# A change to a kernel

A Trainium2 kernel in Tile. Each change is traced through the code before it is run; then its result is given, and at the end why.

## The inputs

From the reference program:

~~~python
D_MODEL = 1024
BATCH = 1
SEQ = 256
DEPTH = 1
N_META = 16
BLOCK = 128
PAD_FRONT = BLOCK - N_META
N_HEADS = 8
QK_NOPE = 64
QK_ROPE = 32
V_DIM = 64
Q_LORA = 256
KV_LORA = 128
ROPE_THETA = 10000.0
ATTN_SCALE = (QK_NOPE + QK_ROPE) ** -0.5
ATTN_WIDTH = N_HEADS * V_DIM
CONV_DIM = 512
CONV_GROUPS = 8
CONV_W = 3
MIX_WIDTH = ATTN_WIDTH + CONV_DIM
IN_COLS = Q_LORA + KV_LORA + QK_ROPE + 3 * CONV_DIM
SPLITS = [Q_LORA, Q_LORA + KV_LORA, Q_LORA + KV_LORA + QK_ROPE,
          Q_LORA + KV_LORA + QK_ROPE + CONV_DIM, Q_LORA + KV_LORA + QK_ROPE + 2 * CONV_DIM]
N_GROUPS = 4
EXPERTS_PER_GROUP = 8
N_EXPERTS = N_GROUPS * EXPERTS_PER_GROUP
TOP_K = 2
D_FF = 256
EPS = 1e-6
NEG_INF = -1e30
LRU_WIDTH = D_MODEL
LRU_BLOCKS = 16
LRU_BLOCK_W = LRU_WIDTH // LRU_BLOCKS
LRU_C = 8.0
CONV_W_2 = 4
ATT_HEADS = 16
ATT_HEAD_DIM = 64
ATT_WIDTH = ATT_HEADS * ATT_HEAD_DIM
Q_BLOCK = 128
D_FF_2 = 4 * D_MODEL
PLE_DIM = 256
NORM_EPS = 1e-6
IN_WIDTH = sum(IN_SPLITS)
def setup_inputs(seed=0):
    out = dict(first_inputs(seed))
    for name, value in second_inputs(seed + 1).items():
        if name != "x":
            out[name + "_2"] = value
    return out
def setup_inputs(seed=0):
    import zlib
    import numpy as np
    out = dict(_drawn_inputs(seed))
    spreads = {}
    factors = {'b_group_router': 4.257,
     'b_expert_router': 2.755,
     'norm_mix_g_2': 7.537,
     'conv_b_2': 3.743,
     'b_rgate_2': 31.076,
     'b_igate_2': 23.48,
     'norm_mlp_g_2': 16.132,
     'norm_ple_g_2': 200.0,
     'norm_final_g_2': 22.251,
     'p_2': 8.426,
     'w_ple_gate_2': 18.304,
     'w_ple_2': 8.485}
    for name, (base, spread) in spreads.items():
        noise = np.random.default_rng([zlib.crc32(name.encode()), seed]).standard_normal(out[name].shape)
        drawn = base * np.exp(spread * noise) if base else spread * noise
        out[name] = __import__('jax').numpy.asarray(drawn.astype(out[name].dtype))
    for name, factor in factors.items():
        out[name] = (out[name] * factor).astype(out[name].dtype)
    return out
~~~

## The kernel

This version passes the check below. Parts that the changes do not touch are left out, as marked.

~~~python
from contextlib import ExitStack
from itertools import chain as chain_iter, zip_longest
import concourse.bass as bass
import concourse.tile as tile
from concourse import mybir
F32 = mybir.dt.float32
F32R = mybir.dt.float32r
BF16 = mybir.dt.bfloat16
I32 = mybir.dt.int32
ACTF = mybir.ActivationFunctionType
ALU = mybir.AluOpType
AX = mybir.AxisListType
# ... lines 13 to 15 left out
T = 256
# ... lines 17 to 20 left out
NE = 128 // C
NG = 32 // NE
def body(tc, I, out):
# ... lines 24 to 28 left out
    small = ctx.enter_context(tc.tile_pool(name="small", bufs=4))
    w_a = ctx.enter_context(tc.tile_pool(name="w_a", bufs=5))
    psum = ctx.enter_context(tc.tile_pool(name="psum", bufs=8, space=PSUM))
    def bank(name="ps"):
        return psum.tile([128, 512], F32, tag="ps", name=name)
# ... lines 34 to 75 left out
    def rsqrt_steps(ms, eng=dve):
        p, n = ms.shape
        t = small.tile([p, 4 * n], F32, tag=f"rs{p}_{n}", name="rs")
# ... lines 79 to 103 left out
    def rsqrt(ms, eng=dve):
        y, steps = rsqrt_steps(ms, eng)
        for _ in steps:
            pass
        return y
    def gain():
        r = []
        for hf in range(2):
# ... lines 112 to 115 left out
            r.append(ps)
        return r
    class Weights:
# ... lines 119 to 125 left out
        def add(self, src, pattern=None, **kw):
# ... lines 127 to 129 left out
            self.todo.append(split)
# ... lines 131 to 140 left out
        def half(self, ap):
            w = self.slot().rearrange("p (c f) -> p c f", c=4)
            nc.sync.dma_start(w, ap.rearrange("(c p) f -> p c f", p=128))
            for c in range(2):
                self.add(w[:, 2 * c:2 * c + 2, :], "p (c f) -> p c f", c=2)
        def split(self):
            t = self.hlpool.tile([128, 2, 1024], F32R, tag="hl", name="hl", bufs=3)
            hl, los = self.todo.pop(0)([t[:, 0, :], t[:, 1, :]])
            self.done.append(hl)
# ... lines 150 to 154 left out
        def next(self, flush=True):
            while self.todo and len(self.done) <= self.ahead:
                self.split()
            if flush:
                self.flush()
            return self.done.pop(0)
# ... lines 161 to 164 left out
    class Late:
        def __init__(self):
            self.q = []
        def add(self, f, delay=1):
            self.q.append((delay, f))
        def step(self):
            q, self.q = self.q, []
            for d, f in q:
                if d > 1:
                    self.q.append((d - 1, f))
                    continue
                g = f() if callable(f) else f
                if g is not None and next(g, self) is not self:
                    self.q.append((1, g))
# ... lines 179 to 181 left out
    def copy_hi(hi, lo, src, g=None, eng=dve):
        if g is None:
            act.copy(hi, src)
# ... lines 185 to 193 left out
    def phase1(pk, pe_, pq, pc, ph, pa, pools, w_g, w_i):
# ... lines 195 to 236 left out
        def conv_tiles(hf):
            tiles = []
            for c0 in (928, 1440, 416):
# ... lines 240 to 242 left out
                tiles.append(w)
# ... lines 244 to 256 left out
        W.todo.append(split_ukv)
# ... lines 258 to 267 left out
        for c in range(2):
            W.todo.append(lambda hl, c=c: split_uq(hl, c))
# ... lines 270 to 290 left out
        def vectors(row, n, dst):
            ps = bank("vT")
            pe.transpose(ps[:, 0:n], row, ident[0:n, 0:n])
            act.copy(dst, ps[:, 0:n])
# ... lines 295 to 306 left out
        for j in (0, 2, 1):
# ... lines 308 to 310 left out
            if j == 0:
                pe.transpose(pst[7][:, 288:296], grow, ident[0:8, 0:8])
                act.copy(gT, pst[7][:, 288:296])
# ... lines 314 to 336 left out
        def proj(w, t0, n, ps, rows=False):
            mm24(ps, lambda k, c: w[k][:, c, :], lambda k, c: hnT[k][:, c, t0:t0 + n], rows)
        class TokenSums:
            def __init__(self, n, last, toks, beside=None):
                self.n, self.last, self.toks, self.beside = n, last, toks, beside
# ... lines 342 to 345 left out
            def sum(self, j):
                if j == 0:
                    self.ps = self.beside.ps[:, 4:8] if self.beside else bank("psn")
                for k, (t0, w) in enumerate(self.toks):
                    pe.matmul(self.ps[0:w, k:k + 1], lhsT=self.sq[j][:, t0:t0 + w], rhs=ones_n[self.n],
                              start=j == 0 and k == 0 and not self.beside, stop=j == self.last, skip_group_check=True)
# ... lines 352 to 383 left out
        def piece(t0, n, ps):
            w = W.next(False)
# ... lines 386 to 419 left out
        def fill(n=1):
            for _ in range(n):
                next(filler, None)
        nkv, nq = TokenSums(128, 0, TOKS), TokenSums(256, 1, ((0, 128), (128, 128)))
        pckv = bank("pckv")[:, 0:TP]
        proj(W.next(), 0, TP, pckv, True)
# ... lines 426 to 431 left out
        proj(W.next(), 0, TP, pkpe)
# ... lines 433 to 436 left out
        for j in range(2):
            pcq = bank("pcq")[:, 0:T]
            proj(W.next(), NM, T, pcq)
# ... lines 440 to 450 left out
        act.copy(kr, pkpe[0:64, :])
        dve.tensor_tensor(kr, kr, rbT[0:64, :], op=ALU.mult)
        fill()
        for i in range(2):
            act.copy(xres[:, i, :].rearrange("t (c p) -> t c p", c=8), xn[:, i, :].rearrange("t (p c) -> t c p", c=8))
# ... lines 456 to 466 left out
        act.copy(fb, fbp)
# ... lines 468 to 474 left out
        ukv = W.next()
        pool.tensor_copy(kT[64:96, 6:8, :], t1.unsqueeze(1).to_broadcast([32, 2, TP]))
        for j in range(4):
            ps = bank("pk")[:, 0:TP]
            mm3(ps, [u[:, 128 * j:128 * j + 128] for u in ukv], ckv, True, True)
            for k in range(2):
                hs = slice(64 * k, 64 * k + 64)
                dve.tensor_tensor(kT[0:64, 2 * j + k, :], ps[hs, :], fb[hs, :], op=ALU.mult)
# ... lines 483 to 487 left out
        for j, (_, n) in enumerate(TOKS):
# ... lines 489 to 496 left out
        uq = [W.next(), W.next()]
# ... lines 498 to 506 left out
        for j in range(2):
# ... lines 508 to 512 left out
            for h in range(4):
                hs = slice(32 * h, 32 * h + 32)
                (pool if h % 2 else dve).tensor_tensor(qT[64:96, 4 * j + h, :], q1[hs, :], q2[hs, :], op=ALU.add)
            for i in range(2):
                ps = uqmm(128 * (2 * j + i))
                act.copy(qT[0:64, 4 * j + 2 * i, :], ps[0:64, :])
                act.copy(qT[0:64, 4 * j + 2 * i + 1, :], ps[64:128, :])
# ... lines 520 to 523 left out
        def scores(h):
# ... lines 525 to 527 left out
            for i in range(2):
# ... lines 529 to 532 left out
                sc.append(ps)
# ... lines 534 to 548 left out
        def turn(h):
# ... lines 550 to 557 left out
            act.copy(pta, p1[:, 0:384])
            act.copy(ptm, p2[0:16, 0:T])
            pts[h] = pta, ptm
        def values(h):
# ... lines 562 to 574 left out
            if h % 2 == 1:
                j = h // 2
                los.append(copy_hi(mrg[1][:, 0, j, :], mrg[1][:, 1, j, :], pso[0][:, 0:T], vT[:, 19 + j:20 + j]))
# ... lines 578 to 587 left out
        def out_mm(half, n, w, ps, i, hf):
            mm3(ps[i][hf], [mrg[half][:, k, n, 128 * i:128 * i + 128] for k in range(2)],
# ... lines 590 to 598 left out
        for n in range(4):
            w = W.next()
# ... lines 601 to 610 left out
        for n in range(2):
            w = W.next()
# ... lines 613 to 638 left out
        def evacuate(i, hf):
            cs = hsl[hf]
            dve.scalar_tensor_tensor(mix[:, i, cs], pm[i][hf], fa[:, i:i + 1], mix[:, i, cs], op0=ALU.mult, op1=ALU.add)
            act.activation(pm[i][hf], mix[:, i, cs], ACTF.Square, scale=1.0 / 32, accum_out=ss[:, i, hf:hf + 1])
            pool.tensor_tensor(my[:, i, :].rearrange("t (c p) -> t p c", c=8)[:, 64 * hf:64 * hf + 64, :],
                               mix[:, i, cs].rearrange("t (p c) -> t p c", c=8),
                               gpost[:, cs].rearrange("t (p c) -> t p c", c=8), op=ALU.mult)
        def add_mixed(i):
            for hf, cs in enumerate(hsl):
                dve.scalar_tensor_tensor(xres[:, i, cs], my[:, i, cs], ys[i], xres[:, i, cs], op0=ALU.mult, op1=ALU.add)
                act.activation(mix[:, i, cs], xres[:, i, cs], ACTF.Square, scale=1.0 / 32, accum_out=ss2[:, i, hf:hf + 1])
# ... lines 650 to 652 left out
            return hn2T[:, c, 128 * i:128 * i + 128], xps[i][c // 4][:, 128 * (c % 4):128 * (c % 4) + 128], gfT[:, c:c + 1]
        def factor():
            m = small.tile([128, 2], F32, tag="mr", name="mr", bufs=1)
            dve.tensor_tensor(m, ss2[:, :, 0], ss2[:, :, 1], op=ALU.add)
            y, g = rsqrt_steps(m)
            yield y
            for _ in g:
                yield y
        w = [W.next(), W.next()]
        lgp = bank("lgp")[:, 0:72].rearrange("p (i e) -> p i e", i=2)
        for i in range(2):
            for hf in range(2):
                for n in range(2):
                    out_mm(1, 2 + n, w[n], pm, i, hf)
                if i and hf:
                    for _ in range(4):
                        next(chains[0])
                evacuate(i, hf)
        for i in range(2):
            xps[i] = [bank("xps") for _ in range(2)]
            to_features(xps, xres, i, ident, True)
        mixed = chain_iter(add_mixed(0), add_mixed(1))
        for _ in chains[0]:
            next(chains[1], None)
        next(mixed)
        for _ in chains[1]:
            pass
        to_features(xps, my, 0, dg[0], False)
        to_features(xps, my, 1, dg[1], False)
        for _ in mixed:
            pass
        times_gain(hn2T[:, 0:4, 0:128], xps[0][0], 0)
        for i, c in [(0, 4), (0, 5), (0, 6), (0, 7), (1, 0), (1, 1), (1, 2), (1, 3)]:
            d, p, g = token_chunk(i, c)
            act.activation(d, p, ACTF.Copy, scale=g)
        for _ in range(12):
            pe.matmul(lgp.rearrange("p i e -> p (i e)")[:, 0:64], lhsT=identb, rhs=identb[:, 0:64], start=True, stop=True)
        for k, r in enumerate(factor()):
            if k in (1, 3, 5, 7):
                d, p, g = token_chunk(1, 4 + k // 2)
                dve.tensor_scalar(d, p, g, None, op0=ALU.mult)
        for i in range(2):
            for c in range(8):
                pe.matmul(lgp[:, i, :], lhsT=hn2T[:, c, 128 * i:128 * i + 128], rhs=rw[:, c, :],
                          start=c == 0, stop=c == 7)
        return hn2T, lgp, r
    def moe(px, pools, hn2T, lgp, r, w_b):
        W = Weights(pools, None)
        def xcol(ps, b, i):
            return ps[b % 4][:, 256 * (b // 4) + 128 * i:256 * (b // 4) + 128 * i + 128]
        def half(name, dt=F32):
            return px.tile([128, 512], dt, tag="half", name=name, bufs=1)
        def load_up(aps, cuts=(0, 8)):
            ws = [W.slot().rearrange("p (c f) -> p c f", c=8) for _ in aps]
            for a, b in zip(cuts, cuts[1:]):
                for w, ap in zip(ws, aps):
                    nc.sync.dma_start(w[:, a:b, :], ap.rearrange("(p c) f -> p c f", c=8)[:, a:b, :])
            return ws
        def load_down(aps, cuts=(0, D)):
            ws = [W.slot().rearrange("p (c f) -> p c f", c=2) for _ in aps]
            for a, b in zip(cuts, cuts[1:]):
                for w, ap in zip(ws, aps):
                    nc.sync.dma_start(w[:, :, a:b], ap.rearrange("(p c) f -> p c f", c=2)[:, :, a:b])
            return ws
        parts = (0, 512, 768, D)
        def load_group(g):
            cut = ((0, 4, 8), parts) if g == NG - 1 else ((0, 8), (0, D))
            ap = [[I[nm][0, NE * g + j] for j in range(NE)] for nm in ("w_gate", "w_up", "w_down")]
            if g == 0:
                *gate, shg, shu, last = load_up(ap[0][:-1] + [I["w_sh_gate"][0], I["w_sh_up"][0]] + ap[0][-1:])
                return (shg, shu), ([gate + [last], load_up(ap[1])], load_down(ap[2]))
            return [load_up(ap[0]), load_up(ap[1], cut[0])], load_down(ap[2], cut[1])
        (shg, shu), g0 = load_group(0)
        groups = [g0]
        hv = [xres[:, i, :].rearrange("t (c p) -> t c p", c=8) for i in range(2)]
        shd = W.slot().rearrange("p (c f) -> p c f", c=2)
        nc.sync.dma_start(shd, I["w_sh_down"][0].rearrange("(c p) f -> p c f", c=2))
        groups += [load_group(g) for g in range(1, NG // 2)]
        psh = [[bank("psh")[:, 0:T] for _ in range(2)] for _ in range(2)]
        def shared_up(k, j, c0=0, c1=8):
            for c in range(c0, c1):
                pe.matmul(psh[k][j], lhsT=(shg, shu)[k][:, c, 128 * j:128 * j + 128], rhs=hn2T[:, c, :],
                          start=c == 0, stop=c == 7)
        shared_up(0, 0)
        def st(n, name):
            return px.tile([128, 2, n], F32, tag=f"st{n}", name=name, bufs=6)
        def by_group(a):
            return a.rearrange("p i (g e) -> p i g e", g=4)
        temps = half("temps")
        lg = temps[:, 0:72].rearrange("p (i e) -> p i e", i=2)
        for i in range(2):
            dve.scalar_tensor_tensor(lg[:, i, :], lgp[:, i, :], r[:, i:i + 1], rb, op0=ALU.mult, op1=ALU.add)
        def first_max(val, m, eq, k, oh):
            sh = list(val.shape)
            def bc(a):
                return a.unsqueeze(len(sh) - 1).to_broadcast(sh)
            rmp = ramp[:, 0:sh[-1]].unsqueeze(1)
            if len(sh) == 4:
                rmp = rmp.unsqueeze(1)
            dve.reduce_max(m, val, axis=AX.X)
            yield
            dve.tensor_tensor(eq, val, bc(m), op=ALU.is_equal)
            yield
            dve.tensor_tensor(eq, eq, rmp.to_broadcast(sh), op=ALU.mult)
            yield
            dve.reduce_max(k, eq, axis=AX.X)
            yield
            dve.tensor_tensor(oh, eq, bc(k), op=ALU.is_equal)
            yield
        el = by_group(lg[:, :, 4:36])
        m1, m2, kx = [st(4, nm) for nm in ("m1", "m2", "kx")]
        el2, eq, oh1, oh2 = [temps[:, 72 + 64 * k:136 + 64 * k].rearrange("p (i e) -> p i e", i=2) for k in range(4)]
        gm, gk, geq, ge, ohg = px.tile([128, 2], F32, name="gm"), px.tile([128, 2], F32, name="gk"), st(4, "geq"), \
            st(4, "ge"), st(4, "ohg")
        def experts():
            yield from first_max(el, m1, by_group(eq), kx, by_group(oh1))
            dve.scalar_tensor_tensor(by_group(el2), by_group(oh1), NEG, el, op0=ALU.mult, op1=ALU.add)
            yield
            yield from first_max(by_group(el2), m2, by_group(eq), kx, by_group(oh2))
            dve.tensor_tensor(eq, oh1, oh2, op=ALU.add)
            yield
        def best_group():
            gv = lg[:, :, 0:4]
            yield from first_max(gv, gm, geq, gk, ohg)
            dve.tensor_tensor(ge, gv, gm.unsqueeze(2).to_broadcast([128, 2, 4]), op=ALU.subtract)
            act.activation(ge, ge, ACTF.Exp)
            yield
        for _ in zip_longest(experts(), best_group()):
            pass
        og = ohg.unsqueeze(3).to_broadcast([128, 2, 4, 8])
        ohb = px.tile([128, 2, 32], BF16, name="ohb")
        dve.tensor_tensor(by_group(ohb), by_group(eq), og, op=ALU.mult)
        rkp = bank("rkp")[:, 0:64].rearrange("p (i e) -> p i e", i=2)
        pe.matmul(rkp[:, 0, :], lhsT=ltb, rhs=ohb[:, 0, :], start=True, stop=True)
        pe.matmul(rkp[:, 1, :], lhsT=onesb, rhs=ohb[:, 0, :], start=True, stop=False)
        pe.matmul(rkp[:, 1, :], lhsT=ltb, rhs=ohb[:, 1, :], start=False, stop=True)
        e2 = px.tile([128, 2], F32, name="e2")
        dve.tensor_tensor(m2, m2, m1, op=ALU.subtract)
        act.activation(m2, m2, ACTF.Exp)
        rk = px.tile([128, 2, 32], F32, name="rk")
        dve.scalar_tensor_tensor(rk, rkp, 1.0, ohb, op0=ALU.add, op1=ALU.mult)
        def dispatch(g):
            S = px.tile([128, 2, 128], F32, tag="S", name="S", bufs=1)
            es = slice(NE * g, NE * g + NE)
            dve.tensor_tensor(S.rearrange("p i (e c) -> p i e c", e=NE),
                              rk[:, :, es].unsqueeze(3).to_broadcast([128, 2, NE, C]),
                              slot1.unsqueeze(1).unsqueeze(1).to_broadcast([128, 2, NE, C]), op=ALU.is_equal)
            return S
        def gather(S):
            xg = px.tile([128, 8, 128], F32, tag="xg", name="xg", bufs=1)
            for hf in range(2):
                ps = bank("xgp")
# ... lines 805 to 815 stand in the diff
        dve.reciprocal(gw, gw)
        dve.tensor_tensor(m2, m2, ohg, op=ALU.mult)
        dve.reduce_sum(e2, m2, axis=AX.X)
        dve.tensor_scalar(w1, e2, 1.0, None, op0=ALU.add)
        dve.reciprocal(w1, w1)
        dve.tensor_tensor(w1, w1, gw, op=ALU.mult)
        dve.tensor_tensor(e2, w1, e2, op=ALU.mult)
        cw = px.tile([128, 2, 32], F32, name="cw")
        for a, b in ((oh1, w1), (oh2, e2)):
            dve.tensor_tensor(a, a, b.unsqueeze(2).to_broadcast([128, 2, 32]), op=ALU.mult)
        dve.tensor_tensor(oh1, oh1, oh2, op=ALU.add)
        dve.tensor_tensor(by_group(cw), by_group(oh1), og, op=ALU.mult)
        cwo = px.tile([128, 2, 32], F32, name="cwo")
        dve.scalar_tensor_tensor(cwo, rk, float(C), cw, op0=ALU.is_gt, op1=ALU.mult)
        for i in range(2):
            dve.tensor_scalar(cwo[:, i, :], cwo[:, i, :], r[:, i:i + 1], None, op0=ALU.mult)
        def slots(S):
            ps = bank("stp")
            for i in range(2):
                pe.transpose(ps[:, 128 * i:128 * i + 128], S[:, i, :], ident)
            for i in range(2):
                pe.matmul(ps[:, 256:256 + NE], lhsT=S[:, i, :], rhs=cw[:, i, NE * g:NE * g + NE],
                          start=i == 0, stop=i == 1)
            for i in range(2):
                pe.matmul(ps[:, 256 + NE:257 + NE], lhsT=S[:, i, :], rhs=r[:, i:i + 1], start=i == 0, stop=i == 1)
            ST = px.tile([128, T], F32 if g < NG - 1 else F32R, tag="ST", name="ST", bufs=1)
            act.copy(ST, ps[:, 0:T])
            cs = small.tile([128, NE + 2], F32, tag="cws", name="cws")
            dve.tensor_tensor(cs[:, 0:NE], ps[:, 256:256 + NE], qmask, op=ALU.mult)
            dve.reduce_sum(cs[:, NE:NE + 1], cs[:, 0:NE], axis=AX.X)
            rs = cs[:, NE + 1:NE + 2]
            dve.tensor_copy(rs, ps[:, 256 + NE:257 + NE])
            dve.tensor_tensor(cs[:, NE:NE + 1], cs[:, NE:NE + 1], rs, op=ALU.mult)
            return ST, cs[:, NE:NE + 1], rs
        def gemm1(ws, xg, ps, c0=0, c1=8):
            for c in range(c0, c1):
                for j in range(NE):
                    pe.matmul(ps[C * j:C * j + C, :], lhsT=xg[:, c, C * j:C * j + C],
                              rhs=ws[j][:, c, :], start=c == 0, stop=c == 7, tile_position=(0, C * j))
        xps = []
        def x_features(k):
            xps.append(bank("xT"))
# ... lines 858 to 867 stand in the diff
                pe.transpose(ps[:, c, :], hv[:, c, :], ident)
            hidT = px.tile([128, 2, 128], F32, tag="hidT", name="hidT", bufs=1)
            act.copy(hidT, ps)
            return hidT
        def gemm2(wd, hidT, a, b):
            ps = bank("py")[:, 0:b - a]
            cs = slice(a, b)
            for c in range(2):
                for j in range(NE):
                    pe.matmul(ps[C * j:C * j + C, :], lhsT=hidT[:, c, C * j:C * j + C], rhs=wd[j][:, c, cs],
                              start=c == 0, stop=c == 1, tile_position=(0, C * j))
            return ps
        def acc(i, a, b):
            return yacc[i][a // 512][:, a % 512:a % 512 + b - a]
        def scatter(ST, y, a, b):
            for k, part in enumerate(y):
                for i in range(2):
                    pe.matmul(acc(i, a, b), lhsT=ST[:, 128 * i:128 * i + 128], rhs=part, start=False,
                              stop=k == len(y) - 1, skip_group_check=True)
        def shared_rest():
            shared_up(0, 1, 2)
            ps = bank("rsb")[:, 0:T]
            for i in range(2):
                pe.matmul(ps[:, 128 * i:128 * i + 128], lhsT=r[:, i:i + 1].to_broadcast([128, 128]), rhs=ident,
                          start=True, stop=True)
            rT = px.tile([128, T], F32, tag="S", name="rT", bufs=1)
            act.copy(rT, ps)
            for j in range(2):
                shared_up(1, j)
            hs = half("hs").rearrange("p (c t) -> p c t", c=2)
            for j in range(2):
                dve.tensor_tensor(hs[:, j, :], psh[0][j], rT, op=ALU.mult)
                act.activation(hs[:, j, :], hs[:, j, :], ACTF.Silu)
                dve.tensor_tensor(hs[:, j, :], hs[:, j, :], rT, op=ALU.mult)
                dve.tensor_tensor(hs[:, j, :], hs[:, j, :], psh[1][j], op=ALU.mult)
            return hs
        def shared_down(hs):
            for i in range(2):
                for hf in range(2):
                    for c in range(2):
                        pe.matmul(yacc[i][hf], lhsT=hs[:, c, 128 * i:128 * i + 128],
                                  rhs=shd[:, c, 512 * hf:512 * hf + 512], start=c == 0, stop=c == 1)
        def decay():
            lt = px.tile([128, 8, 8], F32, tag="hidT", name="lt", bufs=1)
            lam = vT2[:, 56:64]
            la, th, n_, d_, e_, s_, s2, pl = [lt[:, k, :] for k in range(8)]
            act.activation(la, lam, ACTF.Abs)
            act.activation(th, la, ACTF.Tanh, scale=1.0 / 32)
            dve.tensor_scalar(n_, th, -1.0, 1.0, op0=ALU.mult, op1=ALU.add)
            dve.tensor_scalar(d_, th, 1.0, None, op0=ALU.add)
            dve.reciprocal(d_, d_)
            dve.tensor_tensor(e_, n_, d_, op=ALU.mult)
            for _ in range(4):
                dve.tensor_tensor(e_, e_, e_, op=ALU.mult)
            dve.tensor_scalar(s_, e_, 2.0, None, op0=ALU.add)
            dve.reciprocal(s_, s_)
            dve.tensor_tensor(s_, s_, e_, op=ALU.mult)
            dve.tensor_tensor(s2, s_, s_, op=ALU.mult)
            dve.memset(pl, 1.0 / 15)
            for k in (13, 11, 9, 7, 5, 3, 1):
                dve.tensor_tensor(pl, pl, s2, op=ALU.mult)
                dve.tensor_scalar(pl, pl, 1.0 / k, None, op0=ALU.add)
            dve.tensor_tensor(pl, pl, s_, op=ALU.mult)
            dve.tensor_scalar(la, lam, -1.0, 0.0, op0=ALU.mult, op1=ALU.max)
            dve.scalar_tensor_tensor(la, pl, 2.0, la, op0=ALU.mult, op1=ALU.add)
            dve.tensor_scalar(cpl[:, 0, :], la, -8.0, None, op0=ALU.mult)
            dve.tensor_scalar(cpl[:, 1, :], la, 4.0, None, op0=ALU.mult)
        rmi = px.tile([1, 1], I32, name="rmi")
        def most():
            rmx = px.tile([128, 1], F32, name="rmx")
            dve.reduce_max(rmx, rk, axis=AX.XY)
            ps = bank("rmxp")
            pe.transpose(ps[0:1, 0:128], rmx, ident)
            dve.reduce_max(rmi, ps[0:1, 0:128], axis=AX.X)
        def beyond():
            n_max = nc.values_load(rmi, min_val=0, max_val=T)
            with tc.If(n_max > C):
                with tc.For_i(0, 32, 1) as e:
                    hb = half("hb").rearrange("p (f i t) -> p f i t", f=2, i=2)
                    for fh in range(2):
                        hid = px.tile([128, 256], F32, tag="S", name="hid", bufs=1)
                        for k, nm in enumerate(("w_gate", "w_up")):
                            w = px.tile([128, 8, 128], F32, tag="xg", name="bw", bufs=1)
                            nc.sync.dma_start(w, I[nm][0][bass.ds(e, 1)].rearrange(
                                "e (p c) f -> (e p) c f", c=8)[:, :, 128 * fh:128 * fh + 128])
                            for i in range(2):
                                po = bank("bps")[:, 0:128]
                                for c0 in range(0, 8, 2):
                                    ps = bank("bhc")[:, 0:256]
                                    for c in range(2):
                                        pe.transpose(ps[:, 128 * c:128 * c + 128], hv[i][:, c0 + c, :], ident)
                                    hc = px.tile([128, 2, 128], F32, tag="hidT", name="hc", bufs=1)
                                    times_gain(hc, ps, c0)
                                    for c in range(2):
                                        pe.matmul(po, lhsT=hc[:, c, :], rhs=w[:, c0 + c, :],
                                                  start=c0 + c == 0, stop=c0 + c == 7)
                                hi = hid[:, 128 * i:128 * i + 128]
                                if k == 0:
                                    act.activation(hi, po, ACTF.Silu, scale=r[:, i:i + 1])
                                else:
                                    dve.scalar_tensor_tensor(hi, po, cwo[:, i, 0:1], hi, op0=ALU.mult, op1=ALU.mult)
                        for i in range(2):
                            ps = bank("bht")[:, 0:128]
                            pe.transpose(ps, hid[:, 128 * i:128 * i + 128], ident)
                            act.copy(hb[:, fh, i, :], ps)
                    for fh in range(2):
                        w = px.tile([128, D], F32, tag="xg", name="bw", bufs=1)
                        nc.sync.dma_start(w, I["w_down"][0][bass.ds(e, 1), 128 * fh:128 * fh + 128, :].rearrange(
                            "e p f -> (e p) f"))
                        for i in range(2):
                            for hf in range(2):
                                pe.matmul(yacc[i][hf], lhsT=hb[:, fh, i, :], rhs=w[:, 512 * hf:512 * hf + 512],
                                          start=False, stop=fh == 1, skip_group_check=True)
# ... lines 981 to 994 stand in the diff
                gps = gain()
                sl = W.slot()
                gpf, sqs = sl[:, 0:D], sl[:, D:2 * D]
                for hf in range(2):
# ... lines 999 to 1007 stand in the diff
                x_features(0)
                gemm1(up[1], xg, pu, 4)
                x_features(1)
# ... lines 1011 to 1031 stand in the diff
        cuts = list(zip(parts, parts[1:]))
        def gained(k, i):
            a, b = cuts[k]
            dve.tensor_tensor(hn[:, i, a:b], acc(i, a, b), gpf[:, a:b], op=ALU.mult)
        def finish(k, ps):
            a, b = cuts[k]
            cs = slice(a, b)
            y = [half("yhi", F32R)[:, 0:b - a], ylo[:, 0:b - a]]
            copy2(*y, ps)
            scatter(ST, y, a, b)
            for i in range(2):
                act.activation(sqs[:, cs], acc(i, a, b), ACTF.Square, scale=1.0 / 32, accum_out=ss[:, i, k:k + 1])
# ... lines 1044 to 1051 stand in the diff
            pe.matmul(ps[:, 0:128], lhsT=identb, rhs=identb, start=True, stop=True)
        dg = px.tile([128, 128], F32, tag="S", name="dg", bufs=1)
        ys, steps = [], []
        for i in (1, 0):
            m = small.tile([128, 1], F32, tag="st", name="st")
            dve.reduce_sum(m, ss[:, i, :], axis=AX.X)
            y_, k = rsqrt_steps(m)
            ys.append(y_)
            steps.append(k)
            for _ in range(2 + i):
                next(k)
        for _ in steps[0]:
            next(steps[1], None)
        dve.tensor_scalar(dg, ident, ys[0], None, op0=ALU.mult)
        for _ in steps[1]:
            pass
        hv, xv = [a.rearrange("t (h f) -> t h f", h=2) for a in (hn[:, 0, :], xnat[:, 0, :])]
        for c in range(2):
            gained(2, 1 - c)
            cs = slice(256 * c, 256 * c + 256)
            dve.scalar_tensor_tensor(hv[:, :, cs], hv[:, :, cs], ys[1], xv[:, :, cs], op0=ALU.mult, op1=ALU.add)
        for b in (0, 4, 1, 5, 2, 6, 3, 7):
            pe.matmul(xcol(xps, b, 1), lhsT=hn[:, 1, 128 * b:128 * b + 128], rhs=dg,
                      start=False, stop=b >= 4, skip_group_check=True)
        for b in (0, 4, 1, 5, 2, 6, 3, 7):
            pe.transpose(xcol(xps, b, 0), hn[:, 0, 128 * b:128 * b + 128], ident)
        return xps
    def block2(px, xps):
        W = Weights([w_a], px)
        w_in = I["w_in_2"][0]
        def sect(k):
            return w_in[:, 1024 * k:1024 * k + 1024]
        def all_cols(ap):
            for t in range(ap.shape[1] // 256):
                W.cols(ap[:, 256 * t:256 * t + 256])
        all_cols(sect(0))
        gates = [px.tile([128, 8, 128], F32, name=f"gate{k}") for k in range(2)]
        pt = px.tile([128, 2, 256], F32, name="pt")
        maskT = px.tile([128, 128], BF16, name="maskT")
        negtri = px.tile([128, 128], F32R, name="negtri")
        negone = px.tile([128, 128], F32R, name="negone")
        def h4(name, dt=F32):
            return px.tile([128, 4, T], dt, tag="h4", name=name, bufs=20)
        def sm(name):
            return px.tile([128, T], F32, tag="sm", name=name, bufs=8)
        class Big:
            def __init__(self, name, dt=F32, now=True):
                self.name, self.dt, self.t = name, dt, {}
                if now:
                    self.half(0), self.half(1)
            def half(self, k):
                if k not in self.t:
                    self.t[k] = h4(self.name, self.dt)
                return self.t[k]
            def __call__(self, c):
                return self.half(c // 4)[:, c % 4, :]
        vT = vT2
        xT = xres.rearrange("p i (c t) -> p (i c) t", t=T)
        def acc4(name):
            t = [bank(name) for _ in range(4)]
            return lambda b: t[b % 4][:, T * (b // 4):T * (b // 4) + T]
        class Norm:
            def __init__(self):
                self.t = []
            def square(self, src, t=None, keep=False):
                sq = sm("sq") if t is None else t
                act.activation(sq, src, ACTF.Square)
                if keep or not self.t:
                    self.t.append(sq)
                else:
                    pool.tensor_tensor(self.t[0], self.t[0], sq, op=ALU.add)
            def sum(self):
                self.ps = bank("st")
                sq = [a for t in self.t for a in ([t] if len(t.shape) == 2 else [t[:, k, :] for k in range(2)])]
                for k, a in enumerate(sq):
                    for i in range(2):
# ... lines 1128 to 1131 left out
            def spread(self):
# ... lines 1133 to 1137 left out
                act.copy(self.rT, ps)
        late = Late()
        def piece():
            w = W.next(False)
# ... lines 1142 to 1144 left out
        def blocks(x, fn, fill=None, delay=()):
            for b in range(8):
# ... lines 1147 to 1149 left out
                if fill is not None:
                    next(fill, None)
# ... lines 1152 to 1169 left out
        for hf in range(2):
            for kh in range(2):
                W.half(w_in[512 * kh:512 * kh + 512, 4096 + 512 * hf:4096 + 512 * hf + 512])
# ... lines 1173 to 1217 left out
        next(mixed)
# ... lines 1219 to 1231 left out
        def recurrence():
            for hf in range(2):
                rt, it, a0, tt = [h4(f"lru{k}") for k in range(4)]
                for w, dst, bias in ((gates[0], rt, 40), (gates[1], it, 48)):
                    for b in range(4):
                        ps = bank("pg")[:, 0:T]
# ... lines 1238 to 1274 left out
        for hf in range(2):
            pv = [bank("pv2") for _ in range(2)]
            for n in range(4):
# ... lines 1278 to 1282 left out
                next(rec, None)
# ... lines 1284 to 1287 left out
        for _ in rec:
            pass
# ... lines 1290 to 1294 left out
        half = [slice(64 * e, 64 * e + 64) for e in range(2)]
        def att_z(b):
            z = [bank("z") for _ in range(2)]
            for e, hs in enumerate(half):
                pe.matmul(z[e][:, 0:256], lhsT=kT(b)[hs, 0:128], rhs=qT(b)[hs, :], start=True, stop=False, **mm)
            for e, hs in enumerate(half):
                pe.matmul(z[e][:, 256:384], lhsT=kT(b)[hs, 128:256], rhs=qT(b)[hs, 128:256], start=False, stop=False, **mm)
# ... lines 1302 to 1305 left out
            for e in range(2):
# ... lines 1307 to 1315 left out
                sp.append((hi, lo))
            zs[b], sps[b] = z, sp
        def att_sum(b):
            z, sp = zs.pop(b), sps.pop(b)
            ats[b] = []
            for e in range(2):
# ... lines 1322 to 1326 left out
                at = px.tile([128, 384], F32, tag="at", name="at", bufs=4)
                act.activation(at, z[e][:, 0:384], ACTF.Exp)
                ats[b].append(at)
        def att_v(b):
            at = ats.pop(b)
            po = bank("po2")[:, 0:T]
            for i in range(2):
                for e, hs in enumerate(half):
                    vs = slice(128 * (b % 4) + 64 * e, 128 * (b % 4) + 64 * e + 64)
                    pe.matmul(po[hs, 128 * i:256], lhsT=v[b // 4][:, i, vs], rhs=at[e][:, 256 * i:256 + 128 * i],
# ... lines 1337 to 1356 left out
        next(att)
# ... lines 1358 to 1360 left out
        def att_and_yl():
            for k in range(8):
                next(att)
                if k in (4, 6):
                    j = k // 2 - 2
                    copy2(ylh[0].half(j), ylh[1].half(j), yl.t[j])
                yield
        blocks(hT, scaled(sa), att_and_yl())
        next(att)
# ... lines 1370 to 1382 left out
        for _ in att:
            pass
# ... lines 1385 to 1388 left out
        w = [W.next(), W.next()]
        W.ahead = 2
        for b in range(8):
# ... lines 1392 to 1395 left out
            act.copy(pw(b), ps)
# ... lines 1397 to 1408 left out
        def down(b, u, w, first, last):
            pa_ = acc(b)
            mm3(pa_, [a[:, 128 * b:128 * b + 128] for a in w], u, first and b < 4, last and b >= 4, True)
# ... lines 1412 to 1441 left out
        w = [W.next()]
        W.eng = pool
        w.append(W.next())
# ... lines 1445 to 1458 left out
        xg = {}
# ... lines 1460 to 1470 left out
        def turn(b):
            for i in range(2):
                if b % 4 == 0:
                    fin[i][b // 4] = bank("fin")
                pe.transpose(fin[i][b // 4][:, 128 * (b % 4):128 * (b % 4) + 128], xg[b][:, 128 * i:128 * i + 128],
                             ident)
        def f_ple(b, ps):
# ... lines 1478 to 1485 left out
            xg[b] = g
# ... lines 1487 to 1492 left out
        for _ in tail:
            pass
        ov = out[0].rearrange("(a p) d -> p a d", p=128)
        for hf in range(2):
# ... lines 1497 to 1549 left out
~~~

## The check

Each version is built for the chip and then run in the instruction-level simulator with its race detector on. The run must end, and the outputs must be finite and agree with the reference within bounds. A version can fail by a data race, a semaphore race, a deadlock, NaN or inf, wrong values, a read of memory that it has not written, or a refusal by the build. The simulator fills memory that was never written with NaN and refuses most reads of bytes that still belong to an earlier tile. Tile gives a tile its slot at its first write; tiles of one tag take their slots in the order in which the code first writes them, while other ready work may be reordered; a deadlock over slots is found when the kernel is built. The race detector takes semaphore waits and drains, with what follows from them, as order. Queue order serves between TensorE's matmuls and transposes, except in the row-tile case below; on another engine it does not order a compute instruction's write after an earlier compute instruction's read, whatever the distance. It also counts as data races, when nothing orders them, two engines on one PSUM bank and 32-partition quadrant, reads included; two matmuls from different row tiles of one tiling mode into one bank and quadrant; and two Pool instructions in which different Q7 cores both read or both write the same 16 partitions, the cores being counted from each operand's start partition. A wait on an engine's compute instruction covers its earlier compute instructions. Most reads of SBUF or PSUM bytes last written under another tensor's name are refused, padding included.

## Change 1, to the kernel above

~~~diff
--- before.py
+++ after.py
@@ -805,11 +805,16 @@
                 for c in range(4):
                     for i in range(2):
                         pe.matmul(ps[:, 128 * c:128 * c + 128], lhsT=hv[i][:, 4 * hf + c, :], rhs=S[:, i, :], start=i == 0, stop=i == 1)
+                yield
                 times_gain(xg[:, 4 * hf:4 * hf + 4, :], ps, 4 * hf)
+                yield
+            yield xg
+        def gather_all(S):
+            *_, xg = gather(S)
             return xg
         shared_up(0, 1, 0, 2)
         S = dispatch(0)
-        xg = gather(S)
+        xg = gather_all(S)
         gw = px.tile([128, 2], F32, name="gw")
         w1 = px.tile([128, 2], F32, name="w1")
         dve.reduce_sum(gw, ge, axis=AX.X)
@@ -858,10 +863,10 @@
             for b in (k, k + 4):
                 pe.matmul(xcol(xps, b, 1), lhsT=xnat[:, 1, 128 * b:128 * b + 128], rhs=ident,
                           start=b < 4, stop=False, skip_group_check=True)
-        def hidden(pg, pu, cs, rs):
-            hid = px.tile([128, 256], F32, tag="S", name="hid", bufs=1)
+        def hidden(pg, pu, cs, rs, hid):
             act.activation(hid, pg, ACTF.Silu, scale=rs)
             dve.scalar_tensor_tensor(hid, pu, cs, hid, op0=ALU.mult, op1=ALU.mult)
+        def to_rows(hid):
             ps = bank("htp")[:, 0:256].rearrange("p (c s) -> p c s", c=2)
             hv = hid.rearrange("s (p c) -> s c p", c=2)
             for c in range(2):
@@ -981,14 +986,17 @@
                     tmp = px.tile([128, 2, 32], F32, tag="ST", name="roll", bufs=1)
                     dve.tensor_copy(tmp[:, :, 0:31], cwo[:, :, 1:32])
                     dve.tensor_copy(cwo[:, :, 0:31], tmp[:, :, 0:31])
+        def scattered(ST, py):
+            for hf in range(2):
+                y = half("y")
+                (act.copy if hf else dve.tensor_copy)(y, py[hf])
+                yield
+                scatter(ST, [y], 512 * hf, 512 * hf + 512)
+        pend = iter(())
         for g in range(NG):
-            if g == NG // 2:
-                beyond()
-                groups += [load_group(k) for k in range(NG // 2, NG)]
-                S = dispatch(g)
-                xg = gather(S)
             up, wd = groups[g]
-            if g == NG - 1:
+            last = g == NG - 1
+            if last:
                 xnat = w_b.tile([128, 2 * D], F32, tag="w", name="xnat").rearrange("p (i d) -> p i d", i=2)
                 for i in (1, 0):
                     pool.tensor_copy(xnat[:, i, :].rearrange("t (p c) -> t c p", c=8), hv[i])
@@ -999,9 +1007,14 @@
                     act.copy(gpf[:, 512 * hf:512 * hf + 512], gps[hf])
             ps = bank("pab")
             pg, pu = ps[:, 0:256], ps[:, 256:512]
-            gemm1(up[0], xg, pg)
+            gemm1(up[0], xg, pg, 0, 4)
+            next(pend, None)
+            gemm1(up[0], xg, pg, 4)
+            next(pend, None)
             ST, cs, rs = slots(S)
-            if g < NG - 1:
+            if not last:
+                if g:
+                    S = dispatch(g + 1)
                 gemm1(up[1], xg, pu)
             else:
                 gemm1(up[1], xg, pu, 0, 4)
@@ -1011,21 +1024,33 @@
             if g == 0:
                 most()
                 hs = shared_rest()
+                hid = px.tile([128, 256], F32, tag="S", name="hid", bufs=1)
+                hidden(pg, pu, cs, rs, hid)
+                hidT = to_rows(hid)
+                yacc = [[bank("yacc") for _ in range(2)] for _ in range(2)]
+                shared_down(hs)
+            else:
+                hid = half("hid")[:, 0:256]
+                hidden(pg, pu, cs, rs, hid)
+                if not last:
+                    nxt = gather(S)
+                    next(nxt)
+                hidT = to_rows(hid)
+                if not last:
+                    next(nxt)
+                    *_, xg = nxt
+            if not last:
+                pend = scattered(ST, [gemm2(wd, hidT, 512 * hf, 512 * hf + 512) for hf in range(2)])
+                next(pend)
+            if g == 0:
+                for _ in pend:
+                    pass
+                beyond()
+                groups += [load_group(k) for k in range(NG // 2, NG)]
+                S = dispatch(1)
+                xg = gather_all(S)
             elif g == 1:
                 decay()
-            hidT = hidden(pg, pu, cs, rs)
-            if g + 1 < NG and g + 1 != NG // 2:
-                S = dispatch(g + 1)
-                xg = gather(S)
-            if g + 1 < NG:
-                if g == 0:
-                    yacc = [[bank("yacc") for _ in range(2)] for _ in range(2)]
-                    shared_down(hs)
-                py = [gemm2(wd, hidT, 512 * hf, 512 * hf + 512) for hf in range(2)]
-                for hf in range(2):
-                    y = half("y")
-                    (act.copy if hf else dve.tensor_copy)(y, py[hf])
-                    scatter(ST, [y], 512 * hf, 512 * hf + 512)
         hn = W.slot().rearrange("p (i d) -> p i d", i=2)
         ylo = px.tile([128, 512], F32R, tag="xg", name="ylo", bufs=1)
         ss = small.tile([128, 2, 3], F32, tag="ss6", name="ss6", bufs=1)
@@ -1044,8 +1069,11 @@
                 if k < 2:
                     gained(k, i)
         x_features(2)
+        ps = [gemm2(wd, hidT, *cuts[0])]
         for k in range(3):
-            finish(k, gemm2(wd, hidT, *cuts[k]))
+            if k < 2:
+                ps.append(gemm2(wd, hidT, *cuts[k + 1]))
+            finish(k, ps[k])
         x_features(3)
         ps = bank("idle")
         for _ in range(34):
~~~

### Trace

1. The hunks, in order.
   - `gather` becomes a generator with yields round `times_gain`, and `gather_all` drains it (tag `xg`, banks `xgp`).
   - `hidden` takes `hid`, and `to_rows` does the transposes (bank `htp`, tag `hidT`).
   - `scattered` is new (tag `half`, banks `py`). `beyond()` and the late loads leave the loop head.
   - `gemm1(up[0], ...)` is cut at c=4 with `next(pend, None)` after each part. `dispatch(g + 1)` moves up, behind `slots`, for 0 < g < last.
   - The loop tail is rebuilt: at g=0, `pend` is drained, then come `beyond()`, the loads from NG//2 up, `dispatch(1)` and a gather.
   - The last `gemm2` calls run one cut ahead of `finish`.

2. Sizes. `C` is in omitted lines. `ps[C * j:C * j + C, :]` with `tile_position=(0, C * j)` puts outputs at C*j. The Trainium skill (TensorE) gives column tiles at 0, 32, 64 and 96, so C is at least 32, NE at most 4 and NG at least 8. With C=32, NE=4, NG=8 and NG//2=4.

3. Does the generator give `xg` back? Its yields are None, None, None, None, xg. `gather_all` takes the last. In the loop, the first `next(nxt)` issues the hf=0 matmuls. The second runs `times_gain` for hf=0. `*_, xg = nxt` then runs hf=1 and keeps the tile. The first write to `xg` comes after both `gemm1` calls on the old tile, so the single slot of tag `xg` is free in time.

4. Tag `S`, one slot. At g=0: `dispatch(0)`, read by `slots`; then `rT`, read by `shared_rest`; then `hid`, read by `to_rows`; then `hid` tiles in `beyond`; then `dispatch(1)`. At g=1, `slots(S)` reads S(1), then `dispatch(2)` writes, and its readers are the gather and the next `slots`. At g=NG-1 nothing is dispatched. Each write follows the last read of the tile before it.

5. Tag `half`, one slot, and tag `ST`. For g=1: `hid` is written, read by `to_rows`, then `next(pend)` writes y0. At g=2 the first `next` scatters y0 and writes y1; the second scatters y1 and ends. `slots` writes the new `ST` only afterwards, so old `ST` is still whole for both scatters. At g=0, `for _ in pend` finishes before `beyond` takes `ST` for `roll` and `half` for `hb`. At the last g, `pend` ends before `slots`; `yhi` follows the reads of `hid`. No overlap here.

6. Are accumulation bits harmed by the cut of `gemm1`? The scatters between its parts go to `yacc` banks with `start=False`; `pg` is in `pab`. The start of `pu` clears bits in `pab` only after `pg` is complete. `yacc` is started by `shared_down` before any scatter or `beyond`. Closed.

7. PSUM banks, eight. Middle g: `yacc` 4, up to two `py`, `pab`, then `stp` after y1 has been copied from the second `py`; at most 8. The late stage: `yacc` 4, `xps` 3 after `x_features(2)`, leaving one. `ps.append(gemm2(wd, hidT, *cuts[k + 1]))` stands before `finish(k, ps[k])`, so the second `py` asks for a bank while the first is held. Does that lock? The first is freed by `copy2(*y, ps)`, which needs only the first result and `yhi`/`ylo`, not the second. The copy is ready work and goes ahead, then the second `gemm2`. For cut 2 the bank comes from `yacc[0][0]`, whose last uses are in `finish(0, ...)` and need scatter 0, earlier in the code than that `gemm2`. It serializes but does not lock.

8. `hidT`, one slot: `decay` at g=1 writes `lt` after both `gemm2` calls, since the list in `scattered(ST, [...])` is evaluated at once. `slots` reads the enclosing `g`, still the current group at each call. New operands: `hid` in `half` is F32 SBUF, legal for ACT output, DVE and the transpose.

9. The move of `beyond()`. Before the loop the code still has `groups += [load_group(g) for g in range(1, NG // 2)]`, unchanged. Each weight tile has 8*256 fp32 columns, 8 KiB per partition; `xnat`, [128, 2*D] F32 under the same tag `w`, confirms the size.
   - At C=32 a group takes 4+4+4=12 slots. Groups 1 to 3 take 36 slots, 288 KiB per partition.
   - The Trainium skill (SBUF) leaves about 208 KiB usable per partition, so fewer than 26 such slots exist. With larger C, groups 1 to NG//2-1 need 42 or 45.

10. Old order: group loads 0..NG//2-1, compute of 0..NG//2-1, then `beyond`. Every load written ahead of the block got its slot from compute also ahead of it; the remaining loads stood behind the block. New order: the same loads, compute of group 0 only, `beyond`, compute of group 1 onward. Group 0, `shg`, `shu` and `shd` release at most their own slots. So some loads among groups 1 to 3 can get a slot only from reads in groups 1 and 2, and those reads stand behind `tc.If`.

11. Can those loads slip behind the block? `tc.If(n_max > C)` holds a `tc.For_i`, whose back edge is an all-engine barrier, and it is scheduled as one discrete unit that nothing outside interleaves with. If the unit may be placed while earlier loads still wait for a slot, the loads go behind it and the kernel builds. If everything written before it must be placed first, loads of groups 2 and 3 wait for releases behind the block and the block waits for them: a slot cycle found at build. The printed lines support the second reading: the old code kept the later loads strictly behind `beyond`, at exactly the group where consumption had caught up, which is pointless if loads could pass the block. The builder's rule itself is not printed.

12. Does the block see correct data? `most()` precedes it, `rk` and `cwo` are complete, `hv` and `r` are unchanged, and `cw`, not the rolled `cwo`, serves later `slots`. Values agree with the reference whether `beyond` runs early or late.

13. Weighing: the tag rotations, PSUM counts and accumulation order close. The one open place is the slot supply across the moved control-flow block: at least 36 tiles of 8 KiB are asked for before a block whose far side holds their releases. The forecast is a deadlock over weight slots at build, with a pass left open if loads may be placed after the block.

Verdict before the run: it deadlocks (chance of passing: 42 in 100).

### Result

The version deadlocked.

~~~text
DeadlockException: Deadlock detected!
Tile w_1834 (needed by I-1838, InstDMACopy from kernel.py::709) is waiting for a slot of tag 'w' (without tag= or offset=, a tile's tag is its name) of pool 'w_c6' (bufs=1); all of that tag's slots are held by w_1785.
If the tiles on a line above must be live at the same time, raise bufs= for their tag or give some of them another tag.
  line 1574, in kernel: with _tile.TileContext(nc) as tc:
~~~

## Trying a fix

Steps 9 to 11 found it. Line 709 is in `load_up`: `w_1834` fits group 3's second gate tile and `w_1785` group 1's first, a likely 25-slot rotation. Group 1 is read behind `beyond()`. Only the 39 tiles through group 2 may precede it.

~~~diff
--- before.py
+++ after.py
@@ -728,5 +728,5 @@
         shd = W.slot().rearrange("p (c f) -> p c f", c=2)
         nc.sync.dma_start(shd, I["w_sh_down"][0].rearrange("(c p) f -> p c f", c=2))
-        groups += [load_group(g) for g in range(1, NG // 2)]
+        groups += [load_group(g) for g in range(1, NG // 2 - 1)]
         psh = [[bank("psh")[:, 0:T] for _ in range(2)] for _ in range(2)]
         def shared_up(k, j, c0=0, c1=8):
@@ -1047,5 +1047,5 @@
                     pass
                 beyond()
-                groups += [load_group(k) for k in range(NG // 2, NG)]
+                groups += [load_group(k) for k in range(NG // 2 - 1, NG)]
                 S = dispatch(1)
                 xg = gather_all(S)
~~~

Group 0 with the shared weights takes 15 tiles, and groups 1 and 2 take 24. With 25 slots, the last 14 of these 39 reuse tiles that group 0's compute releases before the block. Group 3 is then requested behind it, in unchanged order. The 25 is inferred from the message, with a margin of one tile. The late PSUM banks and the single `half` slot have not yet been proved by a build, but their rotations close. Chance of passing: 83 in 100.

The patched version passed the check.

The pass confirms that holding group 3's loads behind `beyond()` cures the cycle for the check; the patched version was not run on a chip. "Only the 39 tiles" is a count, not a proven limit: 25 slots plus 15 released tiles would allow 40. The 25 and the tile-to-group match guess at left-out lines. Group 3 gives up its prefetch before the block; the two edits were tested together.

## Why change 1 failed

Tile schedules an `If` as a discrete unit. The failed build shows that here a load written ahead of the block has to get its slot from releases also written ahead of it. Before the change `beyond()` stood at `g == NG // 2`, so the compute of groups 0 to NG//2-1, which frees the slots of the early loads, preceded it.

On a chip. The build stops while the instructions are being ordered, so no program exists and nothing reaches a chip.

The trace in hindsight. The forecast was right. Steps 9 and 10 decided it: the slots asked for by groups 1 to 3, against fewer than 26 that fit, with the releases behind `tc.If`.

Step 11 left open whether loads may "slip behind the block"; the result settles that they did not. Its clause that "loads of groups 2 and 3 wait for releases behind the block" was too wide: the patched version still writes group 2's loads before the block and builds, so of these two groups only group 3's loads waited. The value of C and the lines that define `W.slot()` are left out, so 12 slots per group rests on C=32, though step 9 showed that larger C needs more in all.

Step 7 found that the second `gemm2` bank does not lock. The first result could not test that; the patched version keeps that lookahead and passes, which bears it out.

To carry over. When a control-flow block that keeps its place, as in a `tc.manual_schedule` region, is moved ahead of compute in Tile, count for each pool tag the tiles first written before it, and check that those beyond the tag's slots can reuse slots whose last uses also stand before it.
